# A change to a kernel

A Trainium2 kernel in raw Bass. Each change is traced through the code before it is run; then its result is given, and at the end why.

## The inputs

From the reference program:

~~~python
D_MODEL = 1024
BATCH = 1
SEQ = 256
DEPTH = 1
DEC_BATCH = 1
DEC_SEQ = 64
PAST_LEN = 256
CHUNK = 64
QBLOCK = 128
RMS_EPS = 1e-6
SSM_GROUPS = 32
SSM_GROUP_CH = 16
SSM_WIDTH = SSM_GROUPS * SSM_GROUP_CH
SSM_STATE = 64
DT_MIN = 0.001
DT_MAX = 0.1
MLA_HEADS = 8
QK_NOPE = 64
QK_ROPE = 32
QK_HEAD = QK_NOPE + QK_ROPE
V_HEAD = 64
Q_LORA = 384
KV_LORA = 256
ROPE_BASE = 10000.0
MLA_WIDTH = MLA_HEADS * V_HEAD
MEM_TOKENS = 256
MEM_HEADS = 4
MEM_HEAD = 128
MEM_WIDTH = MEM_HEADS * MEM_HEAD
N_BRANCHES = 3
IN_WIDTH = SSM_WIDTH + Q_LORA + KV_LORA + QK_ROPE + MEM_WIDTH + N_BRANCHES * D_MODEL
N_EXPERT_GROUPS = 4
EXPERTS_PER_GROUP = 8
N_EXPERTS = N_EXPERT_GROUPS * EXPERTS_PER_GROUP
TOP_K_IN_GROUP = 2
EXPERT_FF = 256
kernel_name = "hybrid_s5_mla_memxattn_hiermoe_stream_step"
~~~

The reference program's inputs, by name, type and shape:

~~~text
x_prompt: float32 [1, 256, 1024]
x_sample: float32 [1, 64, 1024]
cache_mla_ckv: float32 [1, 1, 256, 256]
cache_mla_kpe: float32 [1, 1, 256, 32]
cache_ssm_re: float32 [1, 1, 32, 64]
cache_ssm_im: float32 [1, 1, 32, 64]
cache_mem_k: float32 [1, 1, 256, 4, 128]
cache_mem_v: float32 [1, 1, 256, 4, 128]
mem_prompt: float32 [1, 256, 1024]
g_attn: float32 [1, 1024]
w_in: float32 [1, 1024, 4768]
ssm_a_re: float32 [1, 32, 64]
ssm_a_im: float32 [1, 32, 64]
ssm_log_dt: float32 [1, 32]
ssm_b_re: float32 [1, 32, 64, 16]
ssm_b_im: float32 [1, 32, 64, 16]
ssm_c_re: float32 [1, 32, 16, 64]
ssm_c_im: float32 [1, 32, 16, 64]
ssm_d: float32 [1, 512]
w_glu: float32 [1, 512, 2048]
g_qlat: float32 [1, 384]
w_uq: float32 [1, 384, 768]
g_kvlat: float32 [1, 256]
w_ukv: float32 [1, 256, 1024]
g_qn: float32 [1, 96]
g_kn: float32 [1, 96]
w_o_mla: float32 [1, 512, 1024]
g_mem: float32 [1, 1024]
w_mem_kv: float32 [1, 1024, 1024]
g_mqn: float32 [1, 128]
g_mkn: float32 [1, 128]
w_o_mem: float32 [1, 512, 1024]
w_out: float32 [1, 1024, 1024]
g_ffn: float32 [1, 1024]
w_rg: float32 [1, 1024, 4]
b_rg: float32 [1, 4]
w_re: float32 [1, 1024, 32]
b_re: float32 [1, 4, 8]
w_e1: float32 [1, 32, 1024, 256]
w_e3: float32 [1, 32, 1024, 256]
w_e2: float32 [1, 32, 256, 1024]
~~~

## The kernel

This version passes the check below. Parts that the changes do not touch are left out, as marked.

~~~python
import math
from contextlib import ExitStack
import numpy as np
import concourse.bass as bass
from concourse import mybir
F32 = mybir.dt.float32
I32 = mybir.dt.int32
ALU = mybir.AluOpType
ACT = mybir.ActivationFunctionType
AX = mybir.AxisListType
D = 1024
KD = D // 128
SEQ, DEC, PAST, MEMT = 256, 64, 256, 256
TOK = SEQ + DEC
TILES = [(0, 128), (128, 128), (256, 64)]
NT = len(TILES)
# ... lines 17 to 26 left out
NG, EPG = 4, 8
NE, FF = NG * EPG, 256
B = 32
PAIRS, TEAM = NE // 2, 128 // B
TEAMS = NE // TEAM
NJ = (TOK - 1) // B
NOV = (2 * TOK - NE) // B
NBLK = NE + NOV
# ... lines 35 to 43 left out
def layout(parts):
    at, out = 0, {}
    for name, n in parts:
        out[name] = (at, at + n)
# ... lines 48 to 54 stand in the diff
    def put(name, value):
        a, b = CONST[name] if name in CONST else [NCONST + x for x in EARLY[name]]
        c[:, a:b] = np.asarray(value, np.float32).reshape(128, b - a)
    p = np.arange(128)
    put("ident", np.eye(128))
    put("upper", p[:, None] < p[None, :])
    put("ones", np.ones((128, 128)))
    inv = (10000.0 ** (-np.arange(ROPE // 2, dtype=np.float32) / (ROPE // 2))).astype(np.float32)
    rope = np.zeros((128, 3, 2, ROPE), np.float32)
    for n in range(3):
        ang = (p + 128 * n).astype(np.float32)[:, None] * inv[None, :]
        rope[:, n, 0] = np.concatenate([np.cos(ang), np.cos(ang)], 1)
        rope[:, n, 1] = np.concatenate([-np.sin(ang), np.sin(ang)], 1)
    put("rope", rope)
    chunk = p[:, None] // 64
    put("mask0", np.where(p[None, :] // 64 <= chunk, 0, NEG))
    put("mask1", np.where(np.arange(256)[None, :] // 64 <= 2 + chunk, 0, NEG))
    put("iota", np.tile(np.arange(128), (128, 1)))
    put("sel_b", np.stack([p // ST == 0, p // ST == 1], 1))
    even = (p // CH) % 2 == 0
# ... lines 75 to 81 stand in the diff
SLOT_OF = [n % 3 for n in range(len(CHUNKS))]
def groups_of(name):
    return OGROUPS if name.startswith("out") else DGROUPS
def over_d(name, kt, per_tile, slots):
    CHUNKS.extend((f"{name}{g}", kt, per_tile * nd) for g, (d0, nd) in enumerate(groups_of(name)))
# ... lines 87 to 96 left out
CHUNK_NO = {c[0]: n for n, c in enumerate(CHUNKS)}
# ... lines 98 to 102 left out
KQ_UNITS = [("k", j, half) for j in range(5) for half in (0, 1)] + [("q", t, half) for t in range(NT) for half in (0, 1)]
# ... lines 104 to 123 left out
def middle():
# ... lines 125 to 128 left out
    def put(*step):
        nonlocal spent, turn
        out.append(step)
        spent += WORK.get(step[0], 0.5)
        if later:
            out.append(later.pop(0))
        if started and turn < GP and spent >= turn * PACE and not any(x[0].startswith("turn") for x in later):
            start_turn()
# ... lines 137 to 146 left out
        for _ in range(n):
# ... lines 148 to 214 left out
    for t in whole:
        put("mla", "OT", t)
# ... lines 217 to 223 left out
    put("last_y")
    gelu_of(3)
    fill(1)
    put("finals")
    fill(KD)
    for d in range(KD):
        put("outB", d)
    out.extend(later)
# ... lines 232 to 238 stand in the diff
NOT_UNITS = ("turn_in", "turn_scan", "turn_back", "norm_qm", "norm_mk", "norm_kq", "norm_ql", "norm_ck",
             "z0", "z1", "z2", "z3", "last_y", "finals", "s5_sin")
def emptier(unit):
    if unit[0] in ("mem", "mla"):
        return {"S": "act", "PT": "act", "O": "dve", "OT": "act"}[unit[1]]
    return "dve" if unit[0].startswith("out") else "act"
def units_in_order():
    out = [(("xT", t, g), "act") for t in range(NT) for g in range(2)]
    out += [(("u", m), "act") for m in range(4)] + [("par", "act")]
# ... lines 248 to 278 left out
NORM_HEADS = {"x": 1, "m": 1, "ql": 1, "ck": 1, "qm": MH, "mk": MH, "kq": 4, "f": 1}
def norm_rows(key):
# ... lines 281 to 283 left out
    if kind == "kq":
        what, j, _ = KQ_UNITS[n]
        return KEYS[j][1] if what == "k" else TILES[j][1]
    return TILES[n][1]
class Steps:
    def __init__(self, eng, own):
        self.eng, self.own, self.count = eng, own, {}
    def mark(self, ins, sem=None, by=1):
        sem = self.own if sem is None else sem
        ins.then_inc(sem, by)
        self.count[sem] = self.count.get(sem, 0) + by
        return sem, self.count[sem]
    def after(self, *marks):
        for sem, n in marks:
            self.eng.wait_ge(sem, n)
def build(nc, a, o, scratch):
    ctx = ExitStack()
    with ctx:
        def sem(name):
            return ctx.enter_context(nc.semaphore(name))
        def size(shape, dt=F32):
            return -(-mybir.dt.size(dt) * int(np.prod(shape[1:])) // 32) * 32
        def place(at, *tensors):
            out = []
            for name, shape, *dt in tensors:
                out.append(nc.alloc_sbuf_tensor_at(name, shape, dt[0] if dt else F32, offset=at))
                at += size(shape, *dt)
            return out, at
        at0 = 16512
        (X0,), at1 = place(at0, ("X0", [128, NT, D]))
        (qT,), _ = place(at0, ("qT", [128, H, TOK]))
# ... lines 315 to 323 stand in the diff
        (gateB,), _ = place(at4, ("gateB", [128, KD, TOK]))
        (h2,), _ = place(at4, ("h2", [128, NT, D]))
        (qlat, ckv), at6 = place(at5, ("qlat", [128, NT, QL]), ("ckv", [128, 5, KVL + ROPE]))
        (gateA,), _ = place(at5, ("gateA", [128, KD, TOK]))
        (h2T,), _ = place(at5, ("h2T", [128, KD, TOK]))
# ... lines 329 to 348 stand in the diff
        (mkT, qmT), _ = place(at8 + 22528, ("mkT", [128, 2, MH, MEMT]), ("qmT", [128, MH, TOK]))
        (ckT, qlT, V, kT), _ = place(at8, ("ckT", [128, 2, 576]), ("qlT", [128, 3, TOK]), ("V", [128, 5, 512]), ("kT", [128, H, 576]))
        (braw, bpad, craw, cpad), _ = place(at9, ("braw", [128, 2, GP, CH]), ("bpad", [128, 2, GP, 2, CH]), ("craw", [128, 2, 4, ST]),
                                            ("cpad", [128, 2, 4, 2, ST]))
        (P, PT, O), at10 = place(at9, ("P", [128, 2, 512]), ("PT", [128, 2, 512]), ("O", [128, NT, 512]))
        (early,), at11 = place(at10, ("early", [128, NEARLY]))
        (cosT, sinT, wB, wC, rotA, rotB, rotC, hS), at12 = place(
            at11, ("cosT", [128, GP, WIN]), ("sinT", [128, GP, WIN]), ("wB", [128, 2, 4, 128]), ("wC", [128, 2, 4, 128]),
            ("rotA", [128, 2, TOK]), ("rotB", [128, 2, TOK]), ("rotC", [128, 2, TOK]), ("hS", [128, 2, 2, TOK]))
        (finrow,), _ = place(at11, ("finrow", [GP, 4, 128]))
        (hT, oTmem, oTmla), at13 = place(at12, ("hT", [128, KD, TOK]), ("oTmem", [128, 4, TOK]), ("oTmla", [128, 4, TOK]))
        (gsmall,), _ = place(at12 + size(hT.shape) + size(oTmem.shape), ("gsmall", [128, QL + KVL + 2 * QK + 2 * MD]))
        late = max(at13, at8 + 4 * 16384 + 5 * 8192)
        (uT, gelu, mtmp, mergedT, *W), at14 = place(late, ("uT", [128, 4, TOK]), ("gelu", [128, 2, TOK]), ("mtmp", [128, 2, TOK]),
                                                    ("mergedT", [128, KD, TOK]), *[(f"W{i}", [128, WSLOT]) for i in range(WSLOTS)])
        gsig = gelu
        (s5raw, dtraw), _ = place(late + 10240, ("s5raw", [GP, 5, 128]), ("dtraw", [GP, 2]))
        E13, E2 = [None] * UPS, [None] * DOWNS
        at = at8
        for kind, n in (("up", 0), ("up", 1), ("down", 0), ("down", 1), ("up", 2), ("up", 3), ("down", 2), ("down", 3), ("down", 4)):
            if kind == "up":
                (E13[n],), at = place(at, (f"E13_{n}", [128, 2, KD, FF]))
            else:
                (E2[n],), at = place(at, (f"E2_{n}", [128, 2, D]))
        (E2[5], E13[4], E13[5], E13[6]), at15 = place(late, ("E2_5", [128, 2, D]), *[(f"E13_{n}", [128, 2, KD, FF]) for n in (4, 5, 6)])
        PS = ctx.enter_context(nc.psum_tensor("PS", [128, 8, 512], F32))
        BU, YB = 5, 7
        def const(name, rows_=128):
            x, y = CONST[name] if name in CONST else EARLY[name]
            return (cst if name in CONST else early)[0:rows_, x:y]
        ident = const("ident")
        rope = const("rope").rearrange("p (n c d) -> p n c d", n=3, c=2)
# ... lines 381 to 383 left out
        g_qn, g_kn = gsmall[:, o1:o1 + QK], gsmall[:, o1 + QK:o1 + 2 * QK]
        g_mq, g_mk = gsmall[:, o1 + 2 * QK:o1 + 2 * QK + MD], gsmall[:, o1 + 2 * QK + MD:]
        names = """x0_loaded x1_loaded x2_loaded x_again gattn_loaded params_loaded const_loaded early_loaded gains_loaded mem_loaded s5_loaded cache_loaded
            gffn_loaded router_loaded psum_full emptied_act emptied_dve sums_ready rstd_ready h_ready mem_ready
# ... lines 388 to 396 stand in the diff
        up_loaded = [sem(f"up_loaded{i}") for i in range(UPS)]
        down_loaded = [sem(f"down_loaded{i}") for i in range(DOWNS)]
        def bank(key):
            return PS[:, UNIT_NO[key] % RING, :]
        def emptied_at(n):
            who = UNITS[n][1]
            return s["emptied_" + who], sum(1 for _, w in UNITS[:n + 1] if w == who)
        def chunk(name, kt, cols):
            return W[SLOT_OF[CHUNK_NO[name]]][:, 0:kt * cols].rearrange("p (k n) -> p k n", k=kt)
        def chunk_view(name):
            _, kt, cols = CHUNKS[CHUNK_NO[name]]
            return chunk(name, kt, cols)
        def chunk_source(name):
# ... lines 410 to 412 left out
            cols = CHUNKS[CHUNK_NO[name]][2]
            first = {"u0": C_U, "u1": C_U + 256, "ql": C_QL, "kv": C_KV, "qm0": C_QM, "qm1": C_QM + 256}
            if name in first:
                return [(dst, w_in[:, :, first[name]:first[name] + cols])]
# ... lines 417 to 446 left out
        def _(sp):
# ... lines 448 to 509 left out
            sp.wait_ge(s["psum_full"], UNIT_NO["mla", "S", len(MLA_UNITS) - 1] + 1)
# ... lines 511 to 552 left out
            for p in range(PAIRS):
                sp.wait_ge(s["ab_full"], p + 1)
# ... lines 555 to 561 left out
            sp.wait_ge(s["ov_ready"], 2)
            blocks = sp.value_load(ovi[0:1, NOV:NOV + 1], min_val=0, max_val=NOV)
            with sp.Fori(0, NOV) as i:
                with sp.If(i < blocks):
                    e = sp.value_load(ovi[0:1, bass.ds(i, 1)], min_val=0, max_val=NE - 1)
                    sp.wait_ge(s["ov_done"], i + 1)
                    for n in range(2):
                        sp.dma_start(E13[0][:, n, :, :], e13_src[n][:, bass.ds(e, 1), :, :].rearrange("p e k n -> p (e k) n"))\
                            .then_inc(s["ov_w"], 16)
                    sp.dma_start(E2[0][:], e2_src[:, bass.ds(e, 1), :, :].rearrange("p e k n -> p (e k) n")).then_inc(s["ov_w"], 16)
            sp.wait_ge(s["ov_done"], blocks + 1)
            for n, (t, cs) in enumerate(SUMS):
                f, rows_ = TILES[t]
                sp.wait_ge(s["sum_added"], ADDS * (TEAMS - 1) + min(n + len(cs), ADDS))
# ... lines 576 to 580 left out
        def _(pe):
            mm = nc.tensor.matmul
# ... lines 583 to 676 left out
            def attention(kind, units, step, m):
# ... lines 678 to 688 left out
                    _, t, h0, nh = units[m]
# ... lines 690 to 795 left out
            def route(t):
# ... lines 797 to 806 left out
                token_major(("route", t), wr, 0, NG + NE, h2T, f, n, KD)
            for t, (f, n) in enumerate(TILES):
                for g, (d0, nd) in enumerate(DGROUPS):
# ... lines 810 to 813 left out
            pe.wait_ge(s["onehot_ready"], 1)
            out = begin("rank")
            both = Ek[:, 2]
            mm(out[:, 0:NE * NT], const("upper"), both.rearrange("p t e -> p (t e)"), start=True, stop=False)
            mm(out[:, NE * NT:NE * NT + NE], const("ones", DEC), both[0:DEC, NT - 1, :], start=False, stop=False)
            for t in range(NT - 1):
                ins = mm(out[:, NE * (t + 1):NE * (NT + 1)], const("ones"), both[:, t:t + 1, :].broadcast_to([128, NT - t, NE]),
                         start=False, stop=(t == NT - 2))
# ... lines 822 to 845 stand in the diff
                pe.wait_ge(s["xt_ready"], 2 * (p // 2) + 1)
                if p >= 2:
                    pe.wait_ge(s["hid_ready"], p - 1)
                for k in range(KD):
                    if k == 4:
                        pe.wait_ge(s["xt_ready"], 2 * (p // 2) + 2)
                    ins = up_products(k, [(2 * p + n) % UPS for n in range(2)], 64 * (p % 2), p % 2)
                ins.then_inc(s["ab_full"], 1)
            def up_products(k, slots, place_, par):
                for n, slot in enumerate(slots):
                    for j in range(2):
                        r = 64 * n + B * j
                        ins = mm(PS[r:r + B, 2 + par, 0:FF], xT[:, k, place_ + B * n:place_ + B * n + B],
                                 E13[slot][:, :, k, 128 * j:128 * j + 128], start=(k == 0), stop=(k == KD - 1))
                return ins
# ... lines 861 to 871 stand in the diff
                pe.wait_ge(s["ht_ready"], p + 1)
                if p > 0:
                    pe.wait_ge(s["y_dve"], p)
                    pe.wait_ge(s["y_act"], p)
                down_products([(2 * p + n) % DOWNS for n in range(2)], p % 2).then_inc(s["y_mm"], 1)
            def down_products(slots, par):
                for j in range(2):
                    for c in range(2):
                        for n, slot in enumerate(slots):
                            r = 64 * c + B * n
                            ins = mm(PS[r:r + B, 5, :], hidT[:, par, 64 * n + B * j:64 * n + B * j + B],
                                     E2[slot][:, j, 512 * c:512 * c + 512], start=(j == 0), stop=(j == 1))
                return ins
            def sum_products(n, places):
                t, cs = SUMS[n % len(SUMS)]
                f, rows_ = TILES[t]
                for c in cs:
                    r = 64 * c if len(cs) > 1 else 0
                    ins = mm(PS[r:r + rows_, 6 + n % 2, :], WG[0:places, f:f + rows_], yb[0:places, c, :], start=True, stop=True)
                return ins
            def add_team(g, ns):
                for n in ns:
                    m = len(SUMS) * g + n
                    if n == 0:
                        pe.wait_ge(s["weights_ready"], g + 1)
                        pe.wait_ge(s["y_dve"], 2 * g + 2)
                        pe.wait_ge(s["y_act"], 2 * g + 2)
# ... lines 899 to 918 stand in the diff
            pe.wait_ge(s["ov_ready"], 2)
# ... lines 920 to 928 stand in the diff
                        ins = up_products(k, [0], 0, 0)
                    ins.then_inc(s["ov_ab"], 1)
                    pe.wait_ge(s["ov_hid"], i + 1)
# ... lines 932 to 938 stand in the diff
                            pe.wait_ge(s["ov_added"], ADDS * i + added_by(n - 2))
                        sum_products(n, B).then_inc(s["ov_sum_full"], 1)
        @block.scalar
        def _(act):
            st = Steps(act, s["act_step"])
            fn = nc.scalar.activation
            junk_at = [None] * 4
            def full(key):
                act.wait_ge(s["psum_full"], UNIT_NO[key] + 1)
                return bank(key)
            def empty(dst, src, func=ACT.Copy, **kw):
                return st.mark(fn(dst, src, func, **kw), s["emptied_act"])
            def sumsq(key, srcs, *after):
                n = norm_rows(key)
                st.after(*after)
                for h, src in enumerate(srcs):
# ... lines 955 to 1001 left out
            def s5_functions():
                act.wait_ge(s["s5_scaled"], 1)
                fn(s5tmp[:, 2, :], s5tmp[:, 0, :], ACT.Exp).then_inc(s["s5_mag_ready"], 1)
                act.wait_ge(s["s5_reduced"], 1)
                fn(s5tmp[:, 5, :], s5tmp[:, 4, :], ACT.Sin).then_inc(s["s5_sin_ready"], 1)
                fn(s5tmp[:, 6, :], s5tmp[:, 4, :], ACT.Sin, scale=0.5).then_inc(s["s5_sin_ready"], 1)
# ... lines 1008 to 1014 left out
            def attention(kind, units, step, m):
# ... lines 1016 to 1020 left out
                _, t, h0, nh = units[m]
# ... lines 1022 to 1073 left out
            def y_squared(t):
# ... lines 1075 to 1077 left out
                fn(gelu[:, t % 2, :], uT[:, t, :], ACT.Square).then_inc(s["y_square"], 1)
            def y_tanh(t):
                act.wait_ge(s["y_inner"], t + 1)
                fn(gelu[:, t % 2, :], gelu[:, t % 2, :], ACT.Tanh, scale=math.sqrt(2 / math.pi)).then_inc(s["y_tanh"], 1)
            run = {"mkT": memory_keys, "qmT": memory_queries, "qlT": query_latents, "ckT": key_latents, "kq": latents_up,
                   "kqT": heads_transposed, "s5_sin": s5_functions, "s5T": s5_operand, "finals": last_states, "z0": y_squared, "z2": y_tanh}
            for kind, *which in MIDDLE:
# ... lines 1085 to 1088 left out
                elif kind.startswith("gate"):
                    if (kind, which[0]) == ("gateA", 0):
                        act.wait_ge(s["stored"], 16 * 10)
                    dst = {"A": gateA, "B": gateB, "C": mergedT}[kind[-1]]
                    empty(dst[:, which[0], :], full((kind, which[0]))[:, 0:TOK], ACT.Tanh, scale=0.5)
                elif kind in CHUNK_NO:
                    projection(kind, *which)
            for d in range(KD):
                src = full(("glug", d))
                if d >= 2:
                    act.wait_ge(*emptied_at(UNIT_NO["gluv", d - 2]))
                empty(gsig[:, d % 2, :], src[:, 0:TOK], ACT.Tanh, scale=0.5)
            for t, (f, n) in enumerate(TILES):
                act.wait_ge(*emptied_at(UNIT_NO["wout", 2, t]))
                sumsq(("f", t), [X[0:n, t, :]])
                for g in range(2):
                    empty(h2T[:, 4 * g:4 * g + 4, f:f + n], full(("h2T", t, g))[:, 0:4 * n].rearrange("p (k n) -> p k n", k=4))
            act.wait_ge(s["logits_in"], 1)
# ... lines 1107 to 1118 stand in the diff
                if p >= 2:
                    act.wait_ge(s["ht_full"], p - 1)
                fn(hid[:, par, :], PS[:, 2 + par, 0:128], ACT.Tanh, scale=0.5).then_inc(s["tanh_ready"], 1)
            def y_copy(p):
                act.wait_ge(s["y_mm"], p + 1)
# ... lines 1124 to 1146 stand in the diff
        def _(dve):
            st = Steps(dve, s["dve_step"])
            V_ = nc.vector
            def full(key):
                dve.wait_ge(s["psum_full"], UNIT_NO[key] + 1)
                return bank(key)
            def link(ins, sem_=None):
                st.after(st.mark(ins, sem_))
# ... lines 1155 to 1157 left out
            def scaled_rows(dst, src, r, gain, ready):
                V_.scalar_tensor_tensor(dst, src, r, gain, ALU.mult, ALU.mult).then_inc(ready, 1)
            def scaled_heads(rows_, key, heads, gain, ready):
                n = norm_rows(key)
                r = norm(key)
                for h in range(heads):
                    ins = V_.scalar_tensor_tensor(rows_[:, h, :], rows_[:, h, :], r[:, h:h + 1], gain[0:n], ALU.mult, ALU.mult)
# ... lines 1165 to 1251 left out
            def attention(kind, units, step, m):
# ... lines 1253 to 1255 left out
                _, t, h0, nh = units[m]
# ... lines 1257 to 1290 left out
            def gated(kind, d):
# ... lines 1292 to 1367 left out
            V_.tensor_tensor(ex4[:, 0], lg[:, :, 0:NG], r8[:, 0, :, 0:1].broadcast_to([128, NT, NG]), ALU.subtract)\
                .then_inc(s["logits_in"], 1)
            st.after((s["dve_step"], st.count[s["dve_step"]]))
            link(V_.tensor_copy(rs[:, 0, :], i8[:, 0, :, 0]))
            link(V_.tensor_tensor(ex4[:, 2], const("iota")[:, None, 0:NG].broadcast_to([128, NT, NG]),
                                  rs[:, 0, :, None].broadcast_to([128, NT, NG]), ALU.is_equal))
# ... lines 1374 to 1381 left out
            V_.tensor_tensor(rs[:, 4, :], r8[:, 2, :, 1], r8[:, 2, :, 0], ALU.subtract).then_inc(s["logits_in"], 1)
# ... lines 1383 to 1387 left out
            def spread(x, m):
                return x[:, :, None].broadcast_to([128, NT, m])
# ... lines 1390 to 1394 left out
            V_.tensor_tensor(Ek[:, 2], Ek[:, 0], Ek[:, 1], ALU.add).then_inc(s["onehot_ready"], 1)
            dve.wait_ge(s["logits_exp"], 2)
            link(V_.tensor_reduce(rs[:, 8, :], ex4[:, 1], AX.X, ALU.add))
            link(V_.reciprocal(rs[:, 9, :], rs[:, 8, :]))
            link(V_.tensor_scalar(rs[:, 10, :], rs[:, 5, :], 1.0, None, ALU.add))
            link(V_.reciprocal(rs[:, 11, :], rs[:, 10, :]))
            rid, gates = rs[:, 20:22, :], rs[:, 22:24, :]
            link(V_.scalar_tensor_tensor(rs[:, 22, :], rs[:, 11, :], 0.5, rs[:, 9, :], ALU.mult, ALU.mult))
            link(V_.tensor_tensor(rs[:, 23, :], rs[:, 22, :], rs[:, 5, :], ALU.mult))
            src = full("rank")
            n_, nb, incl, excl = cnt[:, 0], cnt[:, 1], cnt[:, 2], cnt[:, 3]
            ek2 = rs[:, 1:3, :]
            rank2, j2, ex2, pos2, home = (rs[:, x:x + 2, :] for x in (12, 14, 16, 18, 6))
            ranks = src[:, 0:NT * NE].rearrange("p (t e) -> p t e", t=NT)
            def of_expert(dst, rows_):
                for k in range(2):
                    st.mark(V_.tensor_tensor(tp[:, k], Ek[:, k], rows_, ALU.mult))
                st.after((s["dve_step"], st.count[s["dve_step"]]))
                return V_.tensor_reduce(dst, tp[:, 0:2], AX.X, ALU.add)
            def wide(x, m):
                return x[:, :, :, None].broadcast_to([128, 2, NT, m])
            st.mark(V_.tensor_copy(n_, src[:, NT * NE:NT * NE + NE]))
            link(of_expert(rank2, ranks), s["emptied_dve"])
# ... lines 1418 to 1431 stand in the diff
                                     const("blocks")[:, None, :].broadcast_to([128, NE, NJ]), ALU.is_gt))
            link(V_.tensor_tensor(jcmp[:], wide(rank2, NJ), const("blocks")[:, None, None, :].broadcast_to([128, 2, NT, NJ]), ALU.is_ge))
            st.mark(V_.tensor_reduce(nb, ncmp[:], AX.X, ALU.add))
            link(V_.tensor_reduce(j2, jcmp[:], AX.X, ALU.add))
            link(V_.tensor_tensor_scan(incl, const("ones")[:, 0:NE], nb, 0.0, ALU.mult, ALU.add))
            link(V_.tensor_tensor(excl, incl, nb, ALU.subtract))
            link(of_expert(ex2, excl[:, None, :].broadcast_to([128, NT, NE])))
            link(V_.scalar_tensor_tensor(ex2, ex2, float(NE - 1), j2, ALU.add, ALU.add))
# ... lines 1440 to 1444 left out
            link(V_.scalar_tensor_tensor(rid, ex2, float(B), rank2, ALU.mult, ALU.add))
            link(V_.tensor_tensor(ovcmp[:], incl[0:1, None, :].broadcast_to([1, NOV, NE]),
                                  const("iota")[0:1, 0:NOV, None].broadcast_to([1, NOV, NE]), ALU.is_le))
            link(V_.tensor_reduce(ovf[:, 0, :], ovcmp[:], AX.X, ALU.add))
            link(V_.tensor_scalar(ovf[:, 1, :], ovf[:, 0, :], float(NE - 1), None, ALU.min))
# ... lines 1450 to 1462 stand in the diff
            def hidden_products(rows_, par, half, n, ready):
                h, ab = hid[0:rows_, par, :], PS[0:rows_, 2 + par, :]
                V_.scalar_tensor_tensor(h, h, 1.0, ab[:, 0:128], ALU.add, ALU.mult).then_inc(half, 1)
                dve.wait_ge(half, n + 1)
                V_.tensor_tensor(h, h, ab[:, 128:256], ALU.mult).then_inc(ready, 1)
            def hid_copy(p):
                par = p % 2
# ... lines 1470 to 1502 stand in the diff
                for c in cs:
                    r = 64 * c if len(cs) > 1 else 0
                    x = X[0:rows_, t, 512 * c:512 * c + 512]
                    yield V_.tensor_tensor(x, x, PS[r:r + rows_, 6 + n % 2, :], ALU.add)
            def add_team(g, ns):
                for n in ns:
                    m = len(SUMS) * g + n
                    dve.wait_ge(s["sum_full"], m + 1)
# ... lines 1511 to 1518 stand in the diff
                hid_copy(p)
                if p > 0 and p % 2 == 0:
                    add_team(p // 2 - 1, range(3, len(SUMS)))
                y_copy(p)
            add_team(TEAMS - 1, range(len(SUMS)))
            dve.wait_ge(s["sum_added"], ADDS * TEAMS)
            dve.sem_inc(s["ov_done"], 1)
            blocks = dve.value_load(ovi[0:1, NOV:NOV + 1], min_val=0, max_val=NOV)
# ... lines 1527 to 1543 stand in the diff
                    V_.tensor_copy(hidT[:, 0, :], PS[:, 4, 0:128]).then_inc(s["ov_ht_ready"], 1)
                    dve.wait_ge(s["ov_y_mm"], i + 1)
                    V_.tensor_copy(yb[0:B, 0, :], PS[0:B, 5, :]).then_inc(s["ov_step"], 1)
                    V_.tensor_copy(yb[0:B, 1, :], PS[64:64 + B, 5, :]).then_inc(s["ov_y_dve"], 1)
                    dve.wait_ge(s["ov_step"], OV_STEPS * i + OV_STEPS)
                    dve.wait_ge(s["ov_y_dve"], i + 1)
                    for n in range(len(SUMS)):
                        dve.wait_ge(s["ov_sum_full"], len(SUMS) * i + n + 1)
                        for ins in sums_of(n):
                            ins.then_inc(s["ov_added"], 1)
                    dve.wait_ge(s["ov_added"], ADDS * i + ADDS)
                    dve.sem_inc(s["ov_done"], 1)
        @block.gpsimd
        def _(pool):
            st = Steps(pool, s["pool_step"])
            g_ = nc.gpsimd
            def link(ins, sem_=None):
                st.after(st.mark(ins, sem_))
            def norms(first, last):
                for n in range(first, last):
                    key = NORMS[n]
                    rows_, heads = norm_rows(key), NORM_HEADS[key[0]]
# ... lines 1566 to 1573 left out
            tmp = [s5tmp[:, n, :] for n in range(19)]
            pool.wait_ge(*emptied_at(UNIT_NO["par"]))
# ... lines 1576 to 1611 left out
            pool.wait_ge(s["psum_full"], UNIT_NO["xT", NT - 1, 1] + 1)
# ... lines 1613 to 1662 left out
    scratch = {"h2": nc.dram_tensor("h2_rows", (TOK, D), F32, kind="Internal").ap(),
               "y": nc.dram_tensor("expert_rows", (NBLK * B, D), F32, kind="Internal").ap()}
# ... lines 1665 to 1667 left out
~~~

## The check

Each version is built for the chip and then run in the instruction-level simulator with its race detector on. The run must end, and the outputs must be finite and agree with the reference within bounds. A version can fail by a data race, a semaphore race, a deadlock, NaN or inf, wrong values, a read of memory that it has not written, or a refusal by the build. The simulator fills memory that was never written with NaN and refuses most reads of bytes that still belong to an earlier tile. The race detector takes semaphore waits and drains, with what follows from them, as order. Queue order serves between TensorE's matmuls and transposes, except in the row-tile case below; on another engine it does not order a compute instruction's write after an earlier compute instruction's read, whatever the distance. It also counts as data races, when nothing orders them, two engines on one PSUM bank and 32-partition quadrant, reads included; two matmuls from different row tiles of one tiling mode into one bank and quadrant; and two Pool instructions in which different Q7 cores both read or both write the same 16 partitions, the cores being counted from each operand's start partition. A wait on an engine's compute instruction covers its earlier compute instructions. Most reads of SBUF or PSUM bytes last written under another tensor's name are refused, padding included.

## Change 1, to the kernel above

~~~diff
--- before.py
+++ after.py
@@ -48,7 +48,7 @@
         at += n
     return out, at
 CONST, NCONST = layout([("ident", 128), ("upper", 128), ("ones", 128), ("iota", 128), ("blocks", NJ),
-                        ("teams", TEAMS), ("places", TEAMS + 1)])
+                        ("teams", TEAMS)])
 EARLY, NEARLY = layout([("rope", 3 * 2 * ROPE), ("mask0", 128), ("mask1", 256), ("sel_b", 2), ("sel_c", 4)])
 def constants():
     c = np.zeros((128, NCONST + NEARLY), np.float32)
@@ -75,7 +75,6 @@
     put("sel_c", np.stack([even, ~even, -1.0 * even, -1.0 * ~even], 1))
     put("blocks", np.tile(B * np.arange(1, NJ + 1), (128, 1)))
     put("teams", np.tile(128 * np.arange(TEAMS), (128, 1)))
-    put("places", p[:, None] + 128 * np.arange(TEAMS + 1)[None, :])
     return c
 CHUNKS = [("u0", KD, 256), ("u1", KD, 256), ("qm0", KD, 256), ("qm1", KD, 256), ("mk0", KD, 256),
           ("mk1", KD, 256), ("mv0", KD, 256), ("mv1", KD, 256), ("ql", KD, QL), ("kv", KD, KVL + ROPE)]
@@ -232,7 +231,7 @@
     return out
 SUMS = [(0, (0,)), (0, (1,)), (1, (0,)), (1, (1,)), (2, (0, 1))]
 ADDS = sum(len(cs) for _, cs in SUMS)
-OV_STEPS = 7
+OV_STEPS = 11
 def added_by(n):
     return ADDS * (n // len(SUMS)) + sum(len(cs) for _, cs in SUMS[:n % len(SUMS) + 1])
 MIDDLE = middle()
@@ -315,9 +314,11 @@
         (X,), _ = place(at0, ("X", [128, NT, D]))
         (cst, halves), at2 = place(at1, ("cst", [128, NCONST]), ("halves", [128, 4]))
         (sums, rstd, means), at3 = place(at2, ("sums", [128, len(NORMS), 4]), ("rstd", [128, len(NORMS), 4]), ("means", [128, len(NORMS), 4]))
-        (hid, hidT, WG, tmp), _ = place(at2, ("hid", [128, 2, 128]), ("hidT", [128, 2, 128]), ("WG", [128, TOK]), ("tmp", [128, NT, 128]))
-        (diag, rid_ov, place_ov), _ = place(at2 + 512, ("diag", [128, 4, TOK]), ("rid_ov", [128, 2, NT]), ("place_ov", [128, 1]))
+        (hid, hidT, WG, tmp, rid_ov), _ = place(at2, ("hid", [128, 2, 128]), ("hidT", [128, 2, 128]), ("WG", [128, TOK]), ("tmp", [128, NT, 128]),
+                                          ("rid_ov", [128, 2, NT]))
+        (ovcmp,), ov_end = place(at2 + size(hid.shape) + size(hidT.shape) + size(WG.shape), ("ovcmp", [1, NOV, NE]))
         (grow,), at4 = place(at3, ("grow", [128, D]))
+        assert ov_end <= at4
         (Hn,), at5 = place(at4, ("Hn", [128, NT, D]))
         (bbar, btmp), _ = place(at4, ("bbar", [128, 2, GP, CH]), ("btmp", [128, 4, GP, CH]))
         (KQ, ropet), _ = place(at4, ("KQ", [128, KQ_BUFS, 4, QK]), ("ropet", [128, 2, 2, 4, ROPE]))
@@ -329,20 +330,19 @@
         (Ek, ncmp, jcmp, cnt, tp), _ = place(
             at5, ("Ek", [128, 3, NT, NE]), ("ncmp", [128, NE, NJ]), ("jcmp", [128, 2, NT, NJ]), ("cnt", [128, 4, NE]),
             ("tp", [128, 2, NT, NE]))
-        (yb, ridgate, S, xT), _ = place(at5, ("yb", [128, 2, D // 2]), ("ridgate", [128, 4, TOK]), ("S", [128, NT, 128]),
-                                        ("xT", [128, KD, 128]))
-        (ovcmp,), _ = place(at5 + size(yb.shape), ("ovcmp", [1, NOV, NE]))
+        (yb, xg, S, Sg, xT), at_routes = place(at5, ("yb", [128, 2, D // 2]), ("xg", [128, D]), ("S", [128, NT, 128]), ("Sg", [128, NT, 128]),
+                                               ("xT", [128, KD, 128]))
         (wr, brow, lg, r8, i8, ex4, prod), at7 = place(
             at6, ("wr", [128, KD, NG + NE]), ("brow", [128, NG + NE]), ("lg", [128, NT, 40]), ("r8", [128, 4, NT, 8]),
             ("i8", [128, 2, NT, 8], mybir.dt.uint32), ("ex4", [128, 3, NT, NG]), ("prod", [128, NT, EPG, NG]))
         (s5par, s5tmp, dskip, carry, finals, soft), _ = place(
             at6, ("s5par", [128, 5, GP]), ("s5tmp", [128, 19, GP]), ("dskip", [128, 4]), ("carry", [128, 2, 3, 4]),
             ("finals", [128, 2, 2, GP]), ("soft", [128, 4, 3, 4]))
-        at8 = at5 + size(yb.shape) + size(ridgate.shape) + size(S.shape) + size(xT.shape) + 768
+        at8 = at_routes + 768
         (junk,), junk_end = place(at7, ("junk", [128, D], mybir.dt.bfloat16))
-        (rs, ridg, ovf, ovi), routes_end = place(at8 - 768, ("rs", [128, 24, NT]), ("ridg", [128, 2, NT, TEAMS]), ("ovf", [1, 2, NOV]),
+        (rs, ridg, ovf, ovi), routes_end = place(at_routes, ("rs", [128, 24, NT]), ("ridg", [128, 2, NT, TEAMS]), ("ovf", [1, 2, NOV]),
                                                  ("ovi", [1, NOV + 1], I32))
-        assert at7 <= at8 - 768 and routes_end <= at8 and junk_end <= at8
+        assert at7 <= at_routes and routes_end <= at8 and junk_end <= at8
         memory = [("mk", [128, 2, 2, 512]), ("mv", [128, 2, 2, 512]), ("qmem", [128, NT, MH * MD])]
         (mk, mv, qmem, mem, memT), at9 = place(at8, *memory, ("mem", [128, 2, D]), ("memT", [128, KD, MEMT]))
         at9 = at8 + 38912
@@ -388,9 +388,9 @@
             s5_raw_ready s5_scaled s5_mag_ready s5_reduced s5_sin_ready s5_den s5_rden s5_tables s5_padded
             bu_full bu_free h_state y_full y_skipped y_square y_inner y_tanh z_ready finals_copied finals_full
             finals_out ql_ready ck_ready qm_ready mk_ready scores_max kq_ready merged h2_ready
-            logits_in logits_exp onehot_ready ov_ready chosen diag_ready spread_full spread_ready weights_ready xt_full xt_ready
+            logits_in logits_exp onehot_ready ov_ready chosen gated rows_full rows_ready weights_full weights_ready xt_full xt_ready
             ab_full tanh_ready hid_ready ht_full ht_ready y_mm y_dve y_act sum_full sum_added
-            ov_w ov_chosen ov_weights ov_xt_full ov_xt_ready ov_ab ov_tanh ov_hid ov_ht_full ov_ht_ready ov_y_mm ov_y_dve ov_sum_full
+            ov_w ov_chosen ov_gated ov_rows_full ov_rows_ready ov_weights_full ov_weights_ready ov_xt_full ov_xt_ready ov_ab ov_tanh ov_hid ov_ht_full ov_ht_ready ov_y_mm ov_y_dve ov_sum_full
             ov_added ov_step ov_done stored pe_passed act_step dve_step pool_step dve_moe ov_half""".split()
         s = {n: sem(n) for n in names}
         chunk_loaded = [sem(f"chunk_loaded{i}") for i in range(WSLOTS)]
@@ -822,24 +822,33 @@
             end(ins)
             pe.wait_ge(s["emptied_dve"], sum(1 for _, w in UNITS if w == "dve"))
             pe.wait_ge(s["emptied_act"], sum(1 for _, w in UNITS if w == "act"))
-            def chosen_rows(ks, cols, full):
-                for k in ks:
+            def chosen_rows(full):
+                for c in range(2):
                     for t, (f, n) in enumerate(TILES):
-                        ins = mm(PS[:, k // 4, 128 * (k % 4):128 * (k % 4) + cols], h2[0:n, t, k::KD], S[0:n, t, 0:cols],
-                                 start=(t == 0), stop=(t == NT - 1))
+                        ins = mm(PS[:, c, :], S[0:n, t, :], h2[0:n, t, 512 * c:512 * c + 512], start=(t == 0), stop=(t == NT - 1))
+                    ins.then_inc(full, 1)
+            def choose(g):
+                pe.wait_ge(s["chosen"], g + 1)
+                if g > 0:
+                    pe.wait_ge(s["xt_ready"], 2 * g)
+                chosen_rows(s["rows_full"])
+            def row_transposes(full):
+                for k in range(KD):
+                    ins = nc.tensor.transpose(PS[:, k // 4, 128 * (k % 4):128 * (k % 4) + 128], xg[:, k::KD], ident)
                     if k % 4 == 3:
                         ins.then_inc(full, 1)
-            def choose(g, ks):
-                if ks[0] == 0:
-                    pe.wait_ge(s["chosen"], g + 1)
-                    if g > 0:
-                        pe.wait_ge(s["xt_ready"], 2 * g)
-                chosen_rows(ks, 128, s["xt_full"])
-            def spread_tables():
-                pe.wait_ge(s["diag_ready"], 1)
-                for n in range(4):
-                    ins = mm(PS[:, 4 + n, 0:TOK], const("ones"), diag[:, n, :], start=True, stop=True)
-                ins.then_inc(s["spread_full"], 1)
+            def x_transposes(g):
+                pe.wait_ge(s["rows_ready"], 2 * g + 2)
+                row_transposes(s["xt_full"])
+            def weight_transposes(full):
+                for t, (f, n) in enumerate(TILES):
+                    ins = nc.tensor.transpose(PS[:, 4, 128 + f:128 + f + n], Sg[0:n, t, :], ident[0:n, 0:n])
+                ins.then_inc(full, 1)
+            def spread(g):
+                pe.wait_ge(s["gated"], g + 1)
+                if g > 0:
+                    pe.wait_ge(s["weights_ready"], g)
+                weight_transposes(s["weights_full"])
             def up(p):
                 for e in (2 * p, 2 * p + 1):
                     pe.wait_ge(up_loaded[e % UPS], 32 * (e // UPS + 1))
@@ -861,11 +870,9 @@
             def hid_transpose(p):
                 par = p % 2
                 pe.wait_ge(s["hid_ready"], p + 1)
-                if p >= 2:
-                    pe.wait_ge(s["ht_ready"], p - 1)
-                if p == 0:
-                    pe.wait_ge(s["spread_ready"], 1)
-                nc.tensor.transpose(PS[:, 4, 128 * par:128 * par + 128], hid[:, par, :], ident).then_inc(s["ht_full"], 1)
+                if p > 0:
+                    pe.wait_ge(s["ht_ready"], p)
+                nc.tensor.transpose(PS[:, 4, 0:128], hid[:, par, :], ident).then_inc(s["ht_full"], 1)
             def down(p):
                 for e in (2 * p, 2 * p + 1):
                     pe.wait_ge(down_loaded[e % DOWNS], 16 * (e // DOWNS + 1))
@@ -899,20 +906,21 @@
                     if m >= 2:
                         pe.wait_ge(s["sum_added"], added_by(m - 2))
                     sum_products(m, 128).then_inc(s["sum_full"], 1)
-            choose(0, range(KD))
+            choose(0)
+            x_transposes(0)
             for p in range(PAIRS):
                 up(p)
-                if p == 0:
-                    spread_tables()
-                elif p % 2 == 0:
+                if p > 0 and p % 2 == 0:
                     add_team(p // 2 - 1, range(3))
-                elif p < PAIRS - 1:
-                    choose(p // 2 + 1, range(6))
+                elif p % 2 == 1 and p < PAIRS - 1:
+                    choose(p // 2 + 1)
                 hid_transpose(p)
                 if p > 0 and p % 2 == 0:
                     add_team(p // 2 - 1, range(3, len(SUMS)))
                 elif p % 2 == 1 and p < PAIRS - 1:
-                    choose(p // 2 + 1, range(6, KD))
+                    x_transposes(p // 2 + 1)
+                if p % 2 == 0:
+                    spread(p // 2)
                 down(p)
             add_team(TEAMS - 1, range(len(SUMS)))
             pe.wait_ge(s["sum_added"], ADDS * TEAMS)
@@ -920,9 +928,13 @@
             blocks = pe.value_load(ovi[0:1, NOV:NOV + 1], min_val=0, max_val=NOV)
             with pe.Fori(0, NOV) as i:
                 with pe.If(i < blocks):
-                    pe.wait_ge(s["ov_chosen"], i + 1)
+                    pe.wait_ge(s["ov_chosen"], NT * i + NT)
                     pe.sem_inc(s["pe_passed"], 1)
-                    chosen_rows(range(KD), B, s["ov_xt_full"])
+                    chosen_rows(s["ov_rows_full"])
+                    pe.wait_ge(s["ov_rows_ready"], 2 * i + 2)
+                    row_transposes(s["ov_xt_full"])
+                    pe.wait_ge(s["ov_gated"], i + 1)
+                    weight_transposes(s["ov_weights_full"])
                     pe.wait_ge(s["ov_xt_ready"], 2 * i + 2)
                     pe.wait_ge(s["ov_w"], 48 * i + 48)
                     for k in range(KD):
@@ -932,7 +944,7 @@
                     nc.tensor.transpose(PS[:, 4, 0:128], hid[:, 0, :], ident).then_inc(s["ov_ht_full"], 1)
                     pe.wait_ge(s["ov_ht_ready"], i + 1)
                     down_products([0], 0).then_inc(s["ov_y_mm"], 1)
-                    pe.wait_ge(s["ov_weights"], i + 1)
+                    pe.wait_ge(s["ov_weights_ready"], i + 1)
                     pe.wait_ge(s["ov_y_dve"], i + 1)
                     for n in range(len(SUMS)):
                         if n >= 2:
@@ -1107,12 +1119,22 @@
             fn(ex4[:, 1], ex4[:, 0], ACT.Exp).then_inc(s["logits_exp"], 1)
             act.wait_ge(s["logits_in"], 2)
             fn(rs[:, 5, :], rs[:, 4, :], ACT.Exp).then_inc(s["logits_exp"], 1)
+            def copies(g, full, dst, ready, *after):
+                for h in range(2):
+                    act.wait_ge(full, 2 * g + h + 1)
+                    for x in after if h == 0 else ():
+                        act.wait_ge(*x)
+                    fn(dst[:, 512 * h:512 * h + 512], PS[:, h, :], ACT.Copy).then_inc(ready, 1)
+            xT_flat = xT[:].rearrange("p k n -> p (k n)")
+            def row_copies(g):
+                copies(g, s["rows_full"], xg, s["rows_ready"], *([(s["xt_full"], 2 * g)] if g > 0 else []))
             def x_copies(g):
-                for h in range(2):
-                    act.wait_ge(s["xt_full"], 2 * g + h + 1)
-                    if g > 0:
-                        act.wait_ge(s["ab_full"], 2 * g)
-                    fn(xT[:, 4 * h:4 * h + 4, :].rearrange("p k n -> p (k n)"), PS[:, h, :], ACT.Copy).then_inc(s["xt_ready"], 1)
+                copies(g, s["xt_full"], xT_flat, s["xt_ready"], *([(s["ab_full"], 2 * g)] if g > 0 else []))
+            def weight_copy(g):
+                act.wait_ge(s["weights_full"], g + 1)
+                if g > 0:
+                    act.wait_ge(s["sum_full"], len(SUMS) * g)
+                fn(WG[:], PS[:, 4, 128:128 + TOK], ACT.Copy).then_inc(s["weights_ready"], 1)
             def gate(p):
                 par = p % 2
                 act.wait_ge(s["ab_full"], p + 1)
@@ -1124,23 +1146,28 @@
                 if p >= 2 and p % 2 == 0:
                     act.wait_ge(s["sum_full"], len(SUMS) * (p // 2))
                 fn(yb[64 * (p % 2):64 * (p % 2) + 64, 1, :], PS[64:128, 5, :], ACT.Copy).then_inc(s["y_act"], 1)
+            row_copies(0)
             x_copies(0)
             for p in range(PAIRS):
                 gate(p)
-                if p == 0:
-                    act.wait_ge(s["spread_full"], 1)
-                    fn(ridgate[:], PS[:, 4:8, 0:TOK], ACT.Copy).then_inc(s["spread_ready"], 1)
-                if p % 2 == 1 and p < PAIRS - 1:
+                if p % 2 == 0:
+                    weight_copy(p // 2)
+                elif p < PAIRS - 1:
+                    row_copies(p // 2 + 1)
                     x_copies(p // 2 + 1)
                 y_copy(p)
             act.wait_ge(s["ov_ready"], 2)
             blocks = act.value_load(ovi[0:1, NOV:NOV + 1], min_val=0, max_val=NOV)
             with act.Fori(0, NOV) as i:
                 with act.If(i < blocks):
+                    act.wait_ge(s["ov_rows_full"], 2 * i + 2)
+                    for h in range(2):
+                        fn(xg[:, 512 * h:512 * h + 512], PS[:, h, :], ACT.Copy).then_inc(s["ov_rows_ready"], 1)
                     act.wait_ge(s["ov_xt_full"], 2 * i + 2)
                     for h in range(2):
-                        fn(xT[:, 4 * h:4 * h + 4, 0:B], PS[:, h, :].rearrange("p (k n) -> p k n", k=4)[:, :, 0:B], ACT.Copy)\
-                            .then_inc(s["ov_xt_ready"], 1)
+                        fn(xT_flat[:, 512 * h:512 * h + 512], PS[:, h, :], ACT.Copy).then_inc(s["ov_xt_ready"], 1)
+                    act.wait_ge(s["ov_weights_full"], i + 1)
+                    fn(WG[:], PS[:, 4, 128:128 + TOK], ACT.Copy).then_inc(s["ov_weights_ready"], 1)
                     act.wait_ge(s["ov_ab"], i + 1)
                     fn(hid[0:64, 0, :], PS[0:64, 2, 0:128], ACT.Tanh, scale=0.5).then_inc(s["ov_tanh"], 1)
         @block.vector
@@ -1418,14 +1445,32 @@
             st.mark(V_.tensor_scalar(pos2, rank2, float(B), FAR, ALU.is_ge, ALU.mult))
             link(V_.scalar_tensor_tensor(home, ek2, float(B), rank2, ALU.mult, ALU.add))
             link(V_.tensor_tensor(home, home, pos2, ALU.add))
-            def same(dst, x, cols):
-                return V_.tensor_tensor(dst, const("iota")[:, None, 0:cols].broadcast_to([128, NT, cols]),
-                                        x[:, :, None].broadcast_to([128, NT, cols]), ALU.is_equal)
-            def chosen(x):
-                st.mark(same(S[:], x[0], 128))
-                link(same(tmp[:], x[1], 128))
-                V_.tensor_tensor(S[:], S[:], tmp[:], ALU.add).then_inc(s["chosen"], 1)
-            chosen([home[:, k, :] for k in range(2)])
+            def first_places(t, x, cols):
+                return V_.tensor_scalar(S[:, t, 0:cols], const("iota")[:, 0:cols], x[:, 0, t], None, ALU.is_equal)
+            def all_places(t, x, cols):
+                return V_.scalar_tensor_tensor(S[:, t, 0:cols], const("iota")[:, 0:cols], x[:, 1, t], S[:, t, 0:cols], ALU.is_equal, ALU.add)
+            def gated_places(k, t, x, cols):
+                return V_.tensor_scalar((Sg, tmp)[k][:, t, 0:cols], const("iota")[:, 0:cols], x[:, k, t], gates[:, k, t:t + 1],
+                                        ALU.is_equal, ALU.mult)
+            def all_gated(cols):
+                return V_.tensor_tensor(Sg[:, :, 0:cols], Sg[:, :, 0:cols], tmp[:, :, 0:cols], ALU.add)
+            def choose(x):
+                for t in range(NT):
+                    at_ = st.mark(first_places(t, x, 128))
+                st.after(at_)
+                for t in range(NT):
+                    ins = all_places(t, x, 128)
+                    if t < NT - 1:
+                        st.mark(ins)
+                ins.then_inc(s["chosen"], 1)
+            def weigh(x):
+                for k in range(2):
+                    for t in range(NT):
+                        at_ = st.mark(gated_places(k, t, x, 128))
+                st.after(at_)
+                all_gated(128).then_inc(s["gated"], 1)
+            choose(home[:, :, :, None])
+            weigh(home[:, :, :, None])
             st.mark(V_.tensor_tensor(ridg[:], wide(home, TEAMS), const("teams")[:, None, None, :].broadcast_to([128, 2, NT, TEAMS]),
                                      ALU.subtract))
             st.mark(V_.tensor_tensor(ncmp[:], n_[:, :, None].broadcast_to([128, NE, NJ]),
@@ -1450,13 +1495,6 @@
             V_.tensor_copy(ovi[:, 0:NOV], ovf[:, 1, :]).then_inc(s["ov_ready"], 1)
             V_.tensor_copy(ovi[:, NOV:], incl[0:1, NE - 1:NE]).then_inc(s["ov_ready"], 1)
             st.mark(V_.tensor_scalar(rid_ov[:], rid, float(NE * B), None, ALU.subtract))
-            st.mark(V_.tensor_copy(place_ov[:], const("places")[:, TEAMS:]))
-            for t, (f, n) in enumerate(TILES):
-                last = V_.tensor_tensor(diag[:, :, f:f + n], ident[:, None, 0:n].broadcast_to([128, 4, n]),
-                                        rs[:, 20:24, t, None].broadcast_to([128, 4, n]), ALU.mult)
-                if t < NT - 1:
-                    st.mark(last)
-            last.then_inc(s["diag_ready"], 1)
             def hidden(p):
                 dve.wait_ge(s["tanh_ready"], p + 1)
                 hidden_products(128, p % 2, s["dve_moe"], p, s["hid_ready"])
@@ -1470,33 +1508,19 @@
                 dve.wait_ge(s["ht_full"], p + 1)
                 if p >= 2:
                     dve.wait_ge(s["y_mm"], p - 1)
-                V_.tensor_copy(hidT[:, par, :], PS[:, 4, 128 * par:128 * par + 128]).then_inc(s["ht_ready"], 1)
+                V_.tensor_copy(hidT[:, par, :], PS[:, 4, 0:128]).then_inc(s["ht_ready"], 1)
             def y_copy(p):
                 dve.wait_ge(s["y_mm"], p + 1)
                 if p >= 2 and p % 2 == 0:
                     dve.wait_ge(s["sum_full"], len(SUMS) * (p // 2))
                 V_.tensor_copy(yb[64 * (p % 2):64 * (p % 2) + 64, 0, :], PS[0:64, 5, :]).then_inc(s["y_dve"], 1)
-            halves_ = (WG[:], tmp[:].rearrange("p t n -> p (t n)")[:, 0:TOK])
-            def weight(k, rows_, place_):
-                return V_.scalar_tensor_tensor(halves_[k][0:rows_], ridgate[0:rows_, k, :], place_[0:rows_], ridgate[0:rows_, 2 + k, :],
-                                               ALU.is_equal, ALU.mult)
-            def both_weights(rows_):
-                return V_.tensor_tensor(WG[0:rows_, :], WG[0:rows_, :], halves_[1][0:rows_], ALU.add)
-            def next_team(p):
-                g = p // 2
-                if p < PAIRS - 1:
-                    dve.wait_ge(s["xt_full"], 2 * g + 2)
-                    if g > 0:
-                        dve.wait_ge(s["weights_ready"], g)
-                    chosen([ridg[:, k, :, g + 1] for k in range(2)])
-                dve.wait_ge(s["spread_ready"], 1)
-                if g > 0:
-                    dve.wait_ge(s["sum_full"], len(SUMS) * g)
-                dve.wait_ge(s["chosen"], min(g + 2, TEAMS))
-                for k in range(2):
-                    at_ = st.mark(weight(k, 128, const("places")[:, g:g + 1]))
-                st.after(at_)
-                both_weights(128).then_inc(s["weights_ready"], 1)
+            def next_team(g):
+                dve.wait_ge(s["rows_full"], 2 * g)
+                dve.wait_ge(s["weights_full"], g)
+                dve.wait_ge(s["gated"], g)
+                x = ridg[:, :, :, g:g + 1]
+                choose(x)
+                weigh(x)
             def sums_of(n):
                 t, cs = SUMS[n % len(SUMS)]
                 rows_ = TILES[t][1]
@@ -1511,8 +1535,8 @@
                     for ins in sums_of(m):
                         ins.then_inc(s["sum_added"], 1)
             for p in range(PAIRS):
-                if p % 2 == 1:
-                    next_team(p)
+                if p % 2 == 1 and p < PAIRS - 1:
+                    next_team(p // 2 + 1)
                 hidden(p)
                 if p > 0 and p % 2 == 0:
                     add_team(p // 2 - 1, range(3))
@@ -1527,17 +1551,18 @@
             with dve.Fori(0, NOV) as i:
                 with dve.If(i < blocks):
                     dve.wait_ge(s["ov_done"], i + 1)
-                    same(S[:, :, 0:B], rid_ov[:, 0], B).then_inc(s["ov_step"], 1)
-                    same(tmp[:, :, 0:B], rid_ov[:, 1], B).then_inc(s["ov_step"], 1)
-                    dve.wait_ge(s["ov_step"], OV_STEPS * i + 2)
-                    V_.tensor_tensor(S[:, :, 0:B], S[:, :, 0:B], tmp[:, :, 0:B], ALU.add).then_inc(s["ov_chosen"], 1)
+                    x = rid_ov[:, :, :, None]
+                    for t in range(NT):
+                        first_places(t, x, B).then_inc(s["ov_step"], 1)
+                    dve.wait_ge(s["ov_step"], OV_STEPS * i + 3)
+                    for t in range(NT):
+                        all_places(t, x, B).then_inc(s["ov_chosen"], 1)
+                    for k in range(2):
+                        for t in range(NT):
+                            gated_places(k, t, x, B).then_inc(s["ov_step"], 1)
+                    dve.wait_ge(s["ov_step"], OV_STEPS * i + 9)
+                    all_gated(B).then_inc(s["ov_gated"], 1)
                     V_.tensor_scalar(rid_ov[:], rid_ov[:], float(B), None, ALU.subtract).then_inc(s["ov_step"], 1)
-                    dve.wait_ge(s["ov_chosen"], i + 1)
-                    for k in range(2):
-                        weight(k, B, place_ov).then_inc(s["ov_step"], 1)
-                    dve.wait_ge(s["ov_step"], OV_STEPS * i + 5)
-                    both_weights(B).then_inc(s["ov_weights"], 1)
-                    V_.tensor_scalar(place_ov[:], place_ov[:], float(B), None, ALU.add).then_inc(s["ov_step"], 1)
                     dve.wait_ge(s["ov_tanh"], i + 1)
                     hidden_products(64, 0, s["ov_half"], i, s["ov_hid"])
                     dve.wait_ge(s["ov_ht_full"], i + 1)
~~~

### Trace

1. The hunks, in order.
- Constants: `places` is removed.
- `OV_STEPS` goes from 7 to 11.
- Layout at `at2`: `diag` and `place_ov` are removed, `rid_ov` follows `tmp`, and `ovcmp` starts at `tmp`'s offset.
- Layout at `at5`: `yb, xg, S, Sg, xT`, then `at_routes`.
- Semaphores: `gated`, `rows_full`, `rows_ready`, `weights_full` and the `ov_` twins.
- PE: `chosen_rows` and `row_transposes` write banks 0 and 1. `weight_transposes` writes bank 4, columns 128 to 447.
- PE `hid_transpose`: always `PS[:, 4, 0:128]`, with a wait on `ht_ready >= p`.
- PE main loop and overflow loop are reordered.
- ACT: `row_copies`, `x_copies`, and `weight_copy`, which reads bank 4.
- DVE: `choose`, `weigh`, `next_team`; `hid_copy` reads `PS[:, 4, 0:128]`; new overflow steps.

2. Space. Per partition, the old group at `at5` was yb 4096 + ridgate 4·320·4 = 5120 + S 1536 + xT 4096 = 14848 bytes. The new one is 4096 + xg 4096 + 1536 + Sg 1536 + 4096 = 15360 bytes. `at8` moves up by 512 bytes and `cst` shrinks by 36. The total cannot be formed from the printed lines. `ovcmp` is NOV·NE·4 bytes with NOV = (640 − 32)//32 = 19, so 2432 bytes at `at2` + 3328. It covers `tmp` (1536 bytes) and `rid_ov` at `at2` + 4864, ending at `at2` + 5760. The assertion `ov_end <= at4` compares this with 4096 plus three norm tables, whose `len(NORMS)` is left out.

3. Aliasing under `ovcmp`. Does its write race with `tmp`? `all_gated` reads `tmp` and increments `gated`, not `dve_step`. Later DVE instructions pass through `link`, which waits on their own completion, and a wait on an engine's compute instruction covers its earlier compute instructions. Several links stand before the `ovcmp` write, so it is ordered after that read. `rid_ov[:]` is written after the linked `tensor_reduce` of `ovcmp`. `tmp` is rewritten in full by `gated_places(1, ...)` in `next_team(1)` before the next read under that name. This place closes.

4. Shapes. `chosen_rows` takes `S[0:n, t, :]` as stationary ([n, 128]) and 512 columns of `h2` as moving, giving [128, 512] fp32, one bank. `row_transposes` puts `xg[:, k::KD]` transposed into 128-column slots, so `xT[:, k, place]` holds feature index k + 8·partition, the same split as the old `h2[0:n, t, k::KD]`. `weight_transposes` writes columns 128–255, 256–383 and 384–447, inside bank 4. The two pointer scalars of `gated_places` are both fp32 (`ridg`, `rid_ov` or `rs`). These operands are legal.

5. Banks 0 and 1, team 0 and team 1. PE `choose(0)` raises `rows_full` to 1 and 2; ACT copies each bank into `xg` after its count. `x_transposes(0)` waits `rows_ready >= 2`, so both reads are done before the banks are overwritten. `x_copies(0)` waits `xt_full` 1 and 2. `choose(1)` waits `xt_ready >= 2` before writing again, `row_copies(1)` waits `xt_full >= 2` before overwriting `xg`, and `x_copies(1)` waits `ab_full >= 2` before overwriting `xT`. Bank 0 is read while PE writes bank 1, a different bank. For g = 7 the values are 14, 14 and 14, the same pattern. These waits hold.

6. `S` and `Sg` rewrites. `next_team(g)` waits `rows_full >= 2g` (PE has read `S`), `weights_full >= g` (PE has read `Sg`) and `gated >= g` (its own read of `tmp`). All three are closed by those lines.

7. Bank 4 at p = 0. The PE order is `up(0)`, `hid_transpose(0)`, `spread(0)`, `down(0)`.
- `hid_transpose(0)` writes `PS[:, 4, 0:128]` and raises `ht_full` to 1.
- DVE `hid_copy(0)`: `dve.wait_ge(s["ht_full"], p + 1)`, then `V_.tensor_copy(hidT[:, par, :], PS[:, 4, 0:128])`, raising `ht_ready` to 1.
- PE `spread(0)`: its only wait is `pe.wait_ge(s["gated"], g + 1)`, since `g > 0` is false. It then writes `PS[:, 4, 128 + f:128 + f + n]` on all 128 partitions.

Does anything order those transposes against the DVE read? `gated` reached 1 in `weigh(home...)`, long before the pair loop, so it says nothing about `hid_copy(0)`. The first PE wait on `ht_ready` is in `down(0)`, `pe.wait_ge(s["ht_ready"], p + 1)`, which comes after `spread(0)`. In the other direction, the DVE copy waits only on `ht_full >= 1`, attached to the transpose issued before the weight transposes. Neither access follows from the other. The columns are disjoint, but the Trainium skill, "PSUM — Partial Sum Buffer", states that two engines on one bank and quadrant collide even at different addresses, and the check counts that pairing as a data race. A TensorE write and a VectorE read of bank 4 are unordered on all four quadrants.

8. Bank 4, ACT against DVE. `weight_copy(0)` waits `weights_full >= 1` and reads `PS[:, 4, 128:128 + TOK]`. It has no wait on `ht_ready`, and `hid_copy(0)` has none on `weights_ready`. Two readers on one bank and quadrant also count, so this is a second unordered pair at p = 0.

9. Bank 4 at p = 1. `hid_transpose(1)` waits `hid_ready >= 2` and `ht_ready >= 1`. `hid_ready` 2 follows `tanh_ready` 2 from `gate(1)`, which ACT issues after `weight_copy(0)`, and a wait on it covers the earlier ACT copy. This pair is ordered. At p = 2 and p = 14, `spread(1)` and `spread(7)` add only `weights_ready >= g`, and `gated >= g + 1` comes from `next_team` one trip earlier. The race of step 7 repeats at every even p.

10. Removed waits. `spread_ready` guarded the old reads of banks 4 to 7 by ACT, which are gone. The old `ht_ready >= p - 1` went with two alternating column slots; the new `ht_ready >= p` covers the single slot.

11. Deadlock before the race? `choose(0)` needs `chosen` 1, given by DVE before the loop. `up(0)` needs `xt_ready` 1 and 2 from `x_copies(0)`. `hid_transpose(0)` needs `hid_ready` 1, which follows `gate(0)` and `ab_full` 1. Every wait up to `spread(0)` is met without a cycle. At p = 1, `next_team(1)` needs `weights_full` 1, given at p = 0, so the chain goes on.

12. Overflow loop. `ov_step` increments per trip: 3 + 6 + 1 + 1 = 11, matching `OV_STEPS`. `ov_chosen` rises by NT = 3 per trip, matching `NT * i + NT`. The `rid_ov` update follows the wait at `+ 9`, which covers its readers. In bank 4 the hid transpose waits `ov_hid`, which follows `ov_tanh`, issued after the ACT copy to `WG`. This loop comes after the main loop in any case.

13. Weighing. The layout assertions depend on lines left out and show no fault in the printed ones. The first fault is step 7: at p = 0, PE's weight transposes into bank 4 and DVE's `hid_copy(0)` read of bank 4 have no order on any schedule, and the ACT read of step 8 comes next. The forecast is a data race by PSUM bank conflict.

Verdict before the run: it fails with a data race (chance of passing: 4 in 100).

### Result

The version failed with a data race.

~~~text
PsumBankConflict: PSUM bank conflict (core 0): DVE READ(PS) and the earlier PE WRITE(PS) both use PSUM bank 4, partitions 0-31, and nothing orders them: the earlier instruction is PE instruction #1168 and engine DVE is only synchronized with PE instructions through #1165.
Prior Instruction I-2121 :  PE Matmult out=[dt.float32@PS_set+2432:[[4096, 128], [1, 64]]] in=[dt.float32@cst_52_set:[[529, 64], [1, 64]], dt.float32@Sg_83_set+256:[[384, 64], [1, 128]]] start_tensor_calc=True stop_tensor_calc=True is_transpose=True tile_size=(64, 128) tile_position=(0, 0)  update:S[weights_full]++1
Current Instruction I-5742 : DVE TensorCopy wait:S[ht_full]>=1 out=[dt.float32@hidT_58_set:[[256, 128], [1, 128]]] in=[dt.float32@PS_set+2048:[[4096, 128], [1, 128]]]  update:S[ht_ready]++1
Prior Instruction Traceback:
  File
~~~

## Trying a fix

Step 7 found this fault: the prior PE Matmult is a `weight_transposes` write of bank 4, the DVE TensorCopy behind `ht_full` >= 1 is `hid_copy(0)`, and nothing orders them on partitions 0-31. The repair places `spread` after that copy, which also orders step 8's ACT read. The traceback is cut.

~~~diff
--- before.py
+++ after.py
@@ -847,4 +847,5 @@
             def spread(g):
                 pe.wait_ge(s["gated"], g + 1)
+                pe.wait_ge(s["ht_ready"], 2 * g + 1)
                 if g > 0:
                     pe.wait_ge(s["weights_ready"], g)
~~~

`hid_copy(2g)` raises `ht_ready` to 2g + 1, so PE writes the weights after that read, and ACT's copy follows through `weights_full`. `down(2g)` already waits for the same count, and `hid_copy(2g)` needs nothing issued after `spread(g)`, so no cycle arises. The next hidden transpose follows the ACT copy through `tanh_ready` and `hid_ready`. The overflow loop has corresponding waits. The remaining risk is a fault, such as a stale alias or count, that this early stop hid. Chance of passing: 88 in 100.

The patched version passed the check.

The pass confirms that waiting for `ht_ready` at 2g + 1 ends the conflict; the patched version was not run on a chip. This is a cure: `spread(g)` follows `hid_copy(2g)`, and ACT's `WG` copy follows `spread(g)`. It gives up only the overlap of PE's weight transposes, and of ACT's copy behind them, with that DVE copy. In the overflow loop, `ov_ht_ready`, `ov_tanh` and `ov_hid` already order bank 4.

## Why change 1 failed

The Trainium skill, "PSUM — Partial Sum Buffer", gives the rule: two engines on one bank and quadrant collide even at disjoint columns. On a chip (not run), an overlap in time raises `PSUM_COLLISION` and can give the reader wrong data. Before the change, PE's next write of bank 4 after `hid_transpose(p)` came behind `down(p)`, which waited `ht_ready >= p + 1`; `spread` now stands ahead of that wait.

The trace in hindsight. Step 7 decided it. Step 2 is false in "`at8` moves up by 512 bytes and `cst` shrinks by 36". `size` rounds up to 32 bytes: 538 columns took 2176 bytes and 529 take 2144, so the place of `cst` shrinks by 32 (36 bytes is only the nine columns' own size), `at5` drops with it, and `at8` rises by 15360 − 14848 − 32 = 480. Step 2 also left `ov_end <= at4` open on the unprinted `len(NORMS)`; the version built and ran, so that assertion and the space hold. The ACT and DVE pair of step 8 and the repeat at every even p in step 9 follow from the code, but neither was reported, since the check stopped at the first conflict. In the patched version one line orders them all, because it stands in `spread` for every g.

To carry over. When a change adds an access to a PSUM bank that is already in use, list the accesses by every engine to that bank and quadrant, reads included, and find what orders each pair that comes from two different engines; disjoint columns do not separate them.
